# A change to a kernel

A Trainium2 kernel in raw Bass. Each change is traced through the code before it is run; then its result is given, and at the end why.

## The inputs

From the reference program:

~~~python
D_MODEL = 1024
BATCH = 1
SEQ = 512
DEPTH = 1
GDN_HEADS = 8
GDN_DK = 128
GDN_DV = 128
GDN_CONV = 4
GDN_CHUNK = 64
FOX_HEADS = 8
FOX_DH = 128
FOX_BLOCK = 128
D_FF = 4 * D_MODEL
EPS = 1e-6
GDN_QK_W = GDN_HEADS * GDN_DK
GDN_V_W = GDN_HEADS * GDN_DV
FOX_W = FOX_HEADS * FOX_DH
IN_SPLITS = (GDN_QK_W, GDN_QK_W, GDN_V_W, GDN_V_W, GDN_HEADS, GDN_HEADS,
             FOX_W, FOX_W, FOX_W, FOX_HEADS, D_MODEL, D_MODEL)
N_IN = sum(IN_SPLITS)
RET_HEADS = 4
RET_QK_DIM = 128
RET_V_DIM = 256
RET_CHUNK = 128
ATTN_Q_HEADS = 16
ATTN_KV_HEADS = 2
ATTN_HEAD_DIM = 64
WINDOW = 128
ATTN_BLOCK = 128
D_FF_2 = -(-8 * D_MODEL // (3 * 256)) * 256
ROPE_THETA = 10000.0
RET_QK = RET_HEADS * RET_QK_DIM
RET_V = RET_HEADS * RET_V_DIM
ATTN_Q = ATTN_Q_HEADS * ATTN_HEAD_DIM
ATTN_KV = ATTN_KV_HEADS * ATTN_HEAD_DIM
SPLITS = [RET_QK, RET_QK, RET_V, RET_V, ATTN_Q, ATTN_KV, ATTN_KV, D_MODEL, D_MODEL]
D_IN = sum(SPLITS)
_drawn_inputs = setup_inputs
def setup_inputs(seed=0):
    out = dict(first_inputs(seed))
    for name, value in second_inputs(seed + 1).items():
        if name != "x":
            out[name + "_2"] = value
    return out
def setup_inputs(seed=0):
    import zlib
    import numpy as np
    out = dict(_drawn_inputs(seed))
    spreads = {}
    factors = {'norm_mix_g': 3.9,
     'gdn_norm_g': 7.448,
     'fox_q_norm_g': 8.0,
     'fox_k_norm_g': 8.0,
     'norm_mlp_g': 2.804,
     'ln1_g_2': 5.96,
     'b_in_2': 3.689,
     'ret_norm_g_2': 24.643,
     'attn_sinks_2': 200.0,
     'ln2_g_2': 17.281,
     'lnf_g_2': 21.591}
    for name, (base, spread) in spreads.items():
        noise = np.random.default_rng([zlib.crc32(name.encode()), seed]).standard_normal(out[name].shape)
        drawn = base * np.exp(spread * noise) if base else spread * noise
        out[name] = __import__('jax').numpy.asarray(drawn.astype(out[name].dtype))
    for name, factor in factors.items():
        out[name] = (out[name] * factor).astype(out[name].dtype)
    return out
~~~

## The kernel

This version passes the check below. Parts that the changes do not touch are left out, as marked.

~~~python
from contextlib import ExitStack
import numpy as np
import concourse.bass as bass
from concourse import mybir
from concourse.alu_op_type import AluOpType as ALU
ACT = mybir.ActivationFunctionType
AX = mybir.AxisListType
F32 = mybir.dt.float32
F32R = mybir.dt.float32r
P = 128
T = 512
NT = T // P
D = 1024
# ... lines 14 to 25 stand in the diff
RET_HEADS = 4
FF2_TILES = 22
KiB = 1024
def slab_order():
# ... lines 30 to 32 left out
    fk, fv = fq + D, fq + 2 * D
# ... lines 34 to 67 left out
    def __init__(self, n, iters, before=None):
# ... lines 69 to 96 left out
def program(nc, dram, out):
    order = slab_order()
    ph_heads = Phase(7, HEADS)
    ph_gates = Phase(2 * AHEAD, 1, ph_heads)
# ... lines 101 to 108 left out
    ph_merge2 = Phase(4, KT - AHEAD2, ph_merge2a)
    ph_out2 = Phase(8, 1, ph_merge2)
    ph_ffn = Phase(24, 2, ph_out2)
# ... lines 112 to 117 stand in the diff
    assert ph_ffn_end.end == len(order)
    with ExitStack() as ctx:
        def at(name, shape, offset, dt=F32):
# ... lines 121 to 159 left out
        mhalf = small("minus_half", [P, 16])
# ... lines 161 to 167 left out
        ps = [ctx.enter_context(nc.psum_tensor(f"bank{n}", [P, T], F32)) for n in range(8)]
        bank_slab = ps[0:2]
        bA, bB, bC, bD, bE, bF = ps[2:8]
        sems = {}
        def sem(name):
            if name not in sems:
                sems[name] = ctx.enter_context(nc.semaphore(name))
            return sems[name]
# ... lines 176 to 178 left out
        def c4(ap):
            return ap.rearrange("p (n c) -> p n c", n=NT)
        def over_cols(ap):
# ... lines 182 to 189 stand in the diff
            if value is not None and not (isinstance(value, int) and value <= 0):
                eng.wait_ge(s, value)
        def load_slab(sp, ph, i, j):
            wait_slab(sp, s_lo, ph, i, j)
            s = ph.slot(j)
            src = dram["slabs"][bass.ds(ph.index(i, j), 1), :, :].rearrange("a p n -> (a p) n")
            sp.dma_start(raw[s][:].rearrange("p k c -> p (k c)"), src).then_inc(s_raw[s], 16)
# ... lines 197 to 209 left out
        def slab_products(pe, ph, i, j, bank, x_hi, x_lo, ks=range(KT), n_k=KT):
# ... lines 211 to 213 left out
            for k in ks:
# ... lines 215 to 217 left out
                mm = pe.matmul(bank, w_lo[s][:, k, :], x_hi[:, k, :], start=False, stop=last)
            if ks[-1] == n_k - 1:
                mm.then_inc(s_used, 1)
        Q_G, Q_LF, Q_LFPREV, Q_GCUM, Q_BETA, Q_EG, Q_EGL, Q_LFC = range(8)
        NQ = 8
        head = Bump(112 * KiB, 196 * KiB)
# ... lines 224 to 230 stand in the diff
        raw_z = head("raw_z", [P, T])
        cq, ck, cv, sz = [head(n, [P, T]) for n in ("cq", "ck", "cv", "silu_z")]
        ssq = head("square_sums", [P, 4, NT])
        S_Q, S_FQ, S_K, S_FK = range(4)
        ssc, rsc, root = head("ssc", [P, 3, NT]), head("rsc", [P, 3, NT]), head("root_powers", [P, 3, NT])
        R_K, R_FQ, R_FK = range(3)
        cols = head("cols", [P, 4, NT])
        C_W, C_NW, C_RFQ, C_VB = range(4)
        dec, q_eps = head("chunk_decay", [P, NT]), head("q_eps", [P, NT])
        e_g, qdec = head("exp_g", [P, T]), head("q_dec", [P, T])
        dt_, bdt, adt = head("decay", [P, T]), head("decay_b", [P, T]), head("tanh_kz", [P, T])
# ... lines 242 to 250 stand in the diff
        st, vn = head("state", [P, P]), head("v_new", [P, P])
        on = dt_
        fkt, fvt = [head(f"fox_{n}", [P, T]) for n in ("k", "v")]
        rows = head("g_and_cum_rows", [P, 2, T])
        g_line, cumr = rows[:, 0, :], rows[:, 1, :]
        sb_, pr, pt = head("logits", [P, T]), head("probs", [P, T]), head("probs_t", [P, T])
# ... lines 257 to 259 left out
        head.at = 183 * KiB
        rawq = [head(f"raw_qkv{n}", [P, 3 + T]) for n in range(3)]
        raw_fq, raw_fk, raw_fv = [head(f"raw_{n}", [P, T]) for n in ("fq", "fk", "fv")]
        gate_home = [at(f"gate_home{n}", [P, T], (176 + 2 * n) * KiB) for n in range(3)]
        gates_ahead = [g[:] for g in gate_home] + [q[:, 3:3 + T] for q in rawq] + [a_out[:], raw_fq[:]]
        pre = Bump(80 * KiB, 112 * KiB)
        x_tok = pre("x_tok", [P, NT, D])
# ... lines 267 to 281 stand in the diff
        LATE = {"cv0.0", "cv0.1", "cv0.2", "cv0.3", "cv1.0", "cv1.1", "cv1.2", "cv1.3", "cv2.0", "cv2.1", "cv2.2",
                "cv2.3", "th0", "th1", "th2", "sl0", "sl1", "sl2", "tq", "tfq", "tk", "tfk", "cola", "colh"}
# ... lines 284 to 379 left out
        def norm_pool_scale(pool, n):
            pool.wait_ge(sem("norm_ms"), n + 1)
            pool.tensor_tensor(r_col[:], ms_col[:], mhalf[:, 0:NT], ALU.pow).then_inc(sem("norm_pool"), 1)
        def norm_pe(pe, n):
# ... lines 384 to 386 left out
            for t in range(NT):
                q = slice(t * P, (t + 1) * P)
                mm = pe.matmul(bF[:, t:t + 1], sq_sum[:, q], ones[:, 0:1], start=True, stop=n != 4)
                if n == 4:
                    mm = pe.matmul(bF[:, t:t + 1], mtmp[1][:, q], ones[:, 0:1], start=False, stop=True)
            mm.then_inc(sem("norm_ps"), 1)
        def norm_pe_row(pe, n):
            pe.wait_ge(sem("norm_pool"), n + 1)
            for t in range(NT):
                mm = pe.transpose(bF[:, t * P:(t + 1) * P], r_col[:, t:t + 1].to_broadcast([P, P]), ident[:])
# ... lines 397 to 702 left out
        L_BANKS = [(bC, bD), (bE, bF)]
        def ret_pe(pe, tiles, transposes):
            def per_round(tokens, ph, i, c):
# ... lines 706 to 716 left out
                def tv():
# ... lines 718 to 728 left out
                def sp(n):
# ... lines 730 to 736 left out
                def ro():
# ... lines 738 to 740 left out
                    for n in range(NT):
                        q = slice(n * P, (n + 1) * P)
                        out_ = (bC, bD)[n // 2][:, (n % 2) * 2 * P:(n % 2 + 1) * 2 * P]
                        mm = pe.matmul(out_, sc_t[:, q], v_tok[:, n, :], start=True, stop=n == 0)
# ... lines 745 to 754 left out
                def logits(a_):
# ... lines 756 to 762 left out
                    for b in range(NT):
                        at_, k0 = 2 * P * (b % 2), max(b - 1, 0) * P
                        for u in range(2):
                            half = slice(64 * u, 64 * u + 64)
                            mm = pe.matmul(L_BANKS[u][b // 2][:, at_ + (P if b == 0 else 0):at_ + 2 * P],
# ... lines 768 to 771 left out
                def probs_t(u):
# ... lines 773 to 777 left out
                    for b in range(NT):
                        for w in range(1 if b == 0 else 0, 2):
                            mm = pe.transpose((bE, bF)[b // 2][:, (2 * (b % 2) + w) * P:(2 * (b % 2) + w + 1) * P],
# ... lines 781 to 783 left out
                def outs(u):
# ... lines 785 to 790 left out
                    for b in range(NT):
                        cols_ = slice((2 * b + u % 2) * 64, (2 * b + u % 2 + 1) * 64)
                        for w in range(1 if b == 0 else 0, 2):
                            val = v_heads[:, bass.ds(c // 2, 1), b - 1 + w, :].rearrange("p a d -> p (a d)")
                            mm = pe.matmul(bA[:, cols_], pt2[:, b, w * P:(w + 1) * P], val,
# ... lines 796 to 815 left out
        def ret_act(act):
# ... lines 817 to 821 left out
            def per_round(tokens, ph, i, c):
# ... lines 823 to 848 left out
                def tv():
# ... lines 850 to 889 left out
        def ret_dve(dve, step):
# ... lines 891 to 903 left out
            def per_round(tokens, ph, i, c):
# ... lines 905 to 964 left out
                def qd():
# ... lines 966 to 968 left out
                def sp(n):
# ... lines 970 to 1008 left out
                def logits(u):
# ... lines 1010 to 1013 left out
                    dst, bd = lg[u % 2], band[:].rearrange("p w c -> p (w c)")
# ... lines 1015 to 1025 left out
                def sums(u):
# ... lines 1027 to 1102 left out
        def ffn_act(act):
            def square(m):
                act.wait_ge(sem("h_new"), 3 * KT + m + 1)
                norm_act_square(act, 4, m)
# ... lines 1107 to 1198 left out
        def _(sp):
            h_view = dram["x_t"].rearrange("(k p) t -> p k t", p=P)
            sp.dma_start(gains[:], dram["gains"]).then_inc(sem("ld_gains"), 16)
            for n, name in enumerate(("ld_x_first", "ld_x")):
                sp.dma_start(h_res[:, 4 * n:4 * n + 4, :], h_view[:, 4 * n:4 * n + 4, :]).then_inc(sem(name), 16)
                sp.dma_start(raw[n][:].rearrange("p k c -> p (k c)"), dram["slabs"][n, :, :]).then_inc(s_raw[n], 16)
            for name, dst, src in (
# ... lines 1206 to 1208 left out
                sp.dma_start(dst, src).then_inc(sem(name), 16)
            sp.dma_start(x_tok[:], dram["x"].rearrange("(n p) d -> p n d", p=P)).then_inc(sem("ld_small"), 16)
            for j in range(2, ph_heads.n):
                s = ph_heads.slot(j)
                if j == SLOTS:
                    for dst, src in ((upper, "upper"), (conv_w, "conv_w"), (level_mask, "level_mask"),
                                     (neg_mask, "neg_mask")):
                        sp.dma_start(dst[:], dram[src]).then_inc(sem("ld_head"), 16)
# ... lines 1217 to 1222 stand in the diff
            for ph in phases:
                if ph is ph_mlp:
                    sp.wait_ge(sem("branch_taken"), 2 * KT + 1)
                    for name, dst in TAB2:
                        sp.dma_start(dst[:], dram[name]).then_inc(sem("ld_tab2"), 16)
                if ph is ph_out1:
                    sp.wait_ge(sem("merged"), 3 * AHEAD + 1)
                    sp.dma_start(h_res[:], h_view).then_inc(sem("ld_x"), 16)
                if ph is ph_ret:
                    sp.wait_ge(sem("u_lo"), 3 * KT)
                    sp.dma_start(h_store[:, :], h_res[:].rearrange("p k t -> p (k t)")).then_inc(sem("stored_h"), 16)
                start = 1 if ph is ph_heads else 0
                if ph.iters - start > 1:
                    with sp.Fori(start, ph.iters) as i:
# ... lines 1237 to 1246 stand in the diff
            sp.wait_ge(sem("stored"), 16 * KT)
        @block.tensor
        def _(pe):
            def tiles(out_, lhs, rhs, start=True, stop=True):
                for n in range(NT):
                    c = slice(n * P, (n + 1) * P)
                    mm = pe.matmul(out_[:, c], lhs[:, c], rhs[:, c], start=start, stop=stop)
                return mm
            def transposes(out_, in_, n=NT):
                for k in range(n):
                    c = slice(k * P, (k + 1) * P)
# ... lines 1258 to 1270 stand in the diff
                    bank = slab_bank(i, j)
                    if t == 0:
# ... lines 1273 to 1275 left out
                        elif i is not None:
                            pe.wait_ge(s_taken, ph_heads.index(i, j) - (1 if j == 0 else 2) + 1)
# ... lines 1278 to 1294 left out
                    transposes(bank, src).then_inc(sem("sq_ps"), 1)
                def gates0():
                    pe.wait_ge(sem("gate_w"), 2)
                    for k in range(KT):
                        for w, x in ((wg_hi, u_hi), (wg_hi, u_lo), (wg_lo, u_hi)):
                            mm = pe.matmul(bA[0:24, :], w[:, k, :], x[:, k, :],
                                           start=k == 0 and w is wg_hi and x is u_hi,
                                           stop=k == KT - 1 and w is wg_lo)
                    mm.then_inc(sem("setup_ps"), 1)
                def gates0t():
                    pe.wait_ge(sem("gate_row"), 1)
                    for n in range(NT):
                        mm = pe.transpose(bB[:, 24 * n:24 * n + 24], g_row[0:24, n * P:(n + 1) * P], ident[0:24, 0:24])
                    mm.then_inc(sem("setup_ps"), 1)
# ... lines 1309 to 1319 left out
                def rows_of(bank, col):
                    for n in range(NT):
                        mm = pe.transpose(bank[:, n * P:(n + 1) * P], col[:, n:n + 1].to_broadcast([P, P]), ident[:])
                    return mm
                def gates3():
                    pe.wait_ge(sem("gl_cols"), 1)
                    pe.transpose(bA[0:2 * HEADS * NT, 0:P], gl_cols[:], ident[:]).then_inc(sem("gl_ps"), 1)
                def fr():
                    pe.wait_ge(sem("rsc"), c + 1)
                    rows_of(bE, rsc[:, R_FK, :]).then_inc(sem("fk_row_ps"), 1)
                def fvt_():
                    pe.wait_ge(s_taken, 7 * c + 6)
                    transposes(bC, raw_fv).then_inc(sem("fvt_ps"), 1)
                def tv():
                    pe.wait_ge(sem("fvt"), c + 1)
                    transposes(bC, cv).then_inc(sem("v_ps"), 1)
                def kk():
                    pe.wait_ge(sem("decay_b"), c + 1)
                    tiles(bA, ck, ck).then_inc(sem("kk_ps"), 1)
                def qk():
                    pe.wait_ge(sem("dif"), c + 1)
# ... lines 1341 to 1376 stand in the diff
                def rec(n):
                    c_ = slice(n * P, (n + 1) * P)
                    if n == 0:
# ... lines 1380 to 1382 left out
                        pe.matmul(bB[:, 0:P], kd[:, c_], vp[:, c_], start=True, stop=True).then_inc(sem("s_ps"), 1)
                        return
                    pe.wait_ge(sem("s_new"), 3 * c + n)
                    pe.matmul(bA[:, 0:P], kp[:, c_], st[:], start=True, stop=True).then_inc(sem("vn_ps"), 1)
                    pe.matmul(bC[:, c_], qdec[:, c_], st[:], start=True, stop=False)
                def rec_v(n):
                    c_ = slice(n * P, (n + 1) * P)
                    pe.wait_ge(sem("v_new"), 3 * c + n)
                    mm = pe.matmul(bC[:, c_], att[:, c_], vn[:], start=False, stop=True)
                    if n < NT - 1:
                        pe.matmul(bB[:, 0:P], kd[:, c_], vn[:], start=True, stop=True).then_inc(sem("s_ps"), 1)
                    else:
                        mm.then_inc(sem("o_ps"), 1)
                def ot():
                    pe.wait_ge(sem("o_scaled"), c + 1)
                    transposes(bA, on).then_inc(sem("o_t_ps"), 1)
                def logits(i_):
                    w = (i_ + 1) * P
                    if i_ == 0:
                        pe.wait_ge(sem("fk"), c + 1)
# ... lines 1403 to 1411 left out
                def outs(i_):
# ... lines 1413 to 1415 left out
                    for j in range(i_ + 1):
                        mm = pe.matmul(bF[:, i_ * P:(i_ + 1) * P], fvt[:, j * P:(j + 1) * P], pt[:, j * P:(j + 1) * P],
                                       start=j == 0, stop=j == i_)
                    if i_ == NT - 1:
                        mm.then_inc(sem("fo_ps"), 1)
                stages = {"gates0": gates0, "gates0t": gates0t, "gates2": gates2, "nrow": lambda: norm_pe_row(pe, 0),
                          "gates3": gates3, "fr": fr,
# ... lines 1423 to 1429 stand in the diff
                    stages[f"r{n}"] = lambda n=n: rec(n)
                    if n > 0:
# ... lines 1432 to 1439 left out
        def _(act):
# ... lines 1441 to 1450 left out
            def head_round(tokens, i, c):
# ... lines 1452 to 1455 left out
                def gates0t():
                    act.wait_ge(sem("setup_ps"), 1)
                    act.copy(g_row[0:24, :], bA[0:24, :]).then_inc(sem("gate_row"), 1)
                def gates1():
                    act.wait_ge(sem("setup_dve"), 2)
                    act.activation(e2[:], e2[:], ACT.Exp).then_inc(sem("act_step"), 1)
                    act.wait_ge(sem("act_step"), 1)
                    act.activation(sp2[:], e2[:], ACT.Ln, bias=1.0).then_inc(sem("setup_act"), 1)
# ... lines 1464 to 1470 left out
                def gates3():
                    n_rows = 2 * HEADS * NT
                    act.wait_ge(sem("gl_ps"), 1)
                    act.copy(gl_rows[0:n_rows, :], bA[0:n_rows, 0:P]).then_inc(sem("gl_rows"), 1)
                    act.wait_ge(sem("gl_rows"), 1)
                    act.dma_start(row_store[:, :], gl_rows[0:n_rows, :]).then_inc(sem("rows_stored"), 16)
                def gates4():
                    act.wait_ge(sem("rows_stored"), 16)
                    act.dma_start(rows[:], row_view[0:1, :, :].to_broadcast([P, 2, T])).then_inc(sem("rows_landed"), 16)
# ... lines 1480 to 1493 left out
                    act.wait_ge(sem("sq_ps"), 4 * i + x + 1)
# ... lines 1495 to 1498 left out
                def fvt_():
                    act.wait_ge(sem("fvt_ps"), c + 1)
                    act.copy(fvt[:], bC[:]).then_inc(sem("fvt"), 1)
                def eg():
                    act.wait_ge(sem("dif"), c + 1)
                    act.activation(e_g[:], g_line, ACT.Exp).then_inc(sem("eg"), 1)
                def dif():
# ... lines 1506 to 1513 stand in the diff
                    for n in range(NT):
                        ins = act.activation(vp[:, n * P:(n + 1) * P], bA[:, n * P:(n + 1) * P], ACT.Copy,
                                             scale=cols[:, C_W, n:n + 1])
                    ins.then_inc(sem("val"), 1)
                def osq():
# ... lines 1519 to 1538 left out
                def nsq():
# ... lines 1540 to 1543 left out
                stages = {"gates0t": gates0t, "gates1": gates1, "gates2": gates2, "nsq": nsq, "gates3": gates3, "gates4": gates4, "eg": eg, "dif": dif,
                          "fvt": fvt_, "vk": vk, "osq": osq}
                for x, tok in enumerate(("tq", "tfq", "tk", "tfk")):
# ... lines 1547 to 1553 stand in the diff
                    stages[f"T{n}"] = lambda n=n: probs_t(n)
                    stages[f"O{n}"] = lambda n=n: outs(n)
# ... lines 1556 to 1558 left out
            head_rounds(act, head_round)
            after_heads_act(act)
        @block.vector
# ... lines 1562 to 1567 stand in the diff
            dve.wait_ge(sem("ld_small"), 80)
            step(dve.tensor_scalar(head_gain[:, 0:1], head_gain[:, 0:1], 0.5, None, ALU.mult))
            step(dve.tensor_tensor(head_gain[:, 2:3], head_gain[:, 2:3], head_gain[:, 1:2], ALU.mult))
            dve.wait_ge(sem("gate_w"), 1)
            dve.tensor_tensor(wg_lo[:], w_gates[:], wg_hi[:].bitcast(F32), ALU.subtract).then_inc(sem("gate_w"), 1)
# ... lines 1573 to 1575 left out
            def head_round(tokens, i, c):
# ... lines 1577 to 1618 left out
                def gates2():
# ... lines 1620 to 1622 left out
                    dve.tensor_copy(gl_cols[:], bB[:, 0:2 * HEADS * NT]).then_inc(sem("gl_cols"), 1)
                    dve.tensor_copy(table[:, :, Q_LFC, :],
                                    bB[:, HEADS * NT:2 * HEADS * NT].rearrange("p (h n) -> p h n", n=NT))
                    dve.tensor_tensor(gtot[:], bC[:, 0:HEADS * NT].rearrange("p (h n) -> p h n", n=NT),
                                      table[:, :, Q_GCUM, :], ALU.subtract).then_inc(sem("setup_dve"), 1)
# ... lines 1628 to 1651 left out
                def cola():
# ... lines 1653 to 1662 left out
                def colb():
# ... lines 1664 to 1672 left out
                def dif():
# ... lines 1674 to 1679 left out
                    ins.then_inc(sem("dif"), 1)
                def bd():
# ... lines 1682 to 1684 left out
                def dm():
                    step(dve.tensor_tensor(c4(dt_[:]), c4(dt_[:]), over_tiles(upper[:]), ALU.mult))
                def qd():
                    dve.wait_ge(sem("eg"), c + 1)
                    dve.tensor_scalar(dec[:], e_g[:, P - 1:T:P], 1.0, None, ALU.mult)
                    step(dve.tensor_tensor(qdec[:], e_g[:], cq[:], ALU.mult))
                def fk():
                    dve.wait_ge(sem("fk_row_ps"), c + 1)
                    dve.scalar_tensor_tensor(out=fkt[:], in0=raw_fk[:], scalar=head_gain[:, 2:3], in1=bE[:],
                                             op0=ALU.mult, op1=ALU.mult).then_inc(sem("fk"), 1)
                def kpd():
                    dve.wait_ge(sem("sq_ps"), 4 * c + S_K + 1)
                    dve.tensor_tensor(c4(kp[:]), c4(bF[:]), over_cols(h_small[:, Q_EG, :]), ALU.mult)
                    dve.tensor_tensor(c4(kd[:]), c4(bF[:]), over_cols(h_small[:, Q_EGL, :]), ALU.mult)\
                        .then_inc(sem("k_rhs"), 1)
                def vp_():
                    dve.wait_ge(sem("v_ps"), c + 1)
                    dve.tensor_tensor(c4(vp[:]), c4(bC[:]), over_cols(cols[:, C_VB, :]), ALU.mult)\
                        .then_inc(sem("v_rhs"), 1)
# ... lines 1704 to 1736 stand in the diff
                        dve.tensor_scalar(c4(zf[0:HB, :])[:, :, HB:P], c4(bC[0:HB, 0:HW]), -1.0, None, ALU.mult)\
                            .then_inc(sem("z_new"), 1)
                def vk():
                    dve.wait_ge(sem("val_kc_ps"), 2 * c + 2)
                    dve.tensor_copy(kp[:], bB[:]).then_inc(sem("kc"), 1)
# ... lines 1742 to 1751 left out
                def rec_v(n):
                    dve.wait_ge(sem("s_ps"), 3 * c + n + 1)
                    dve.scalar_tensor_tensor(out=st[:], in0=st[:], scalar=dec[:, n:n + 1], in1=bB[:, 0:P],
                                             op0=ALU.mult, op1=ALU.add).then_inc(sem("s_new"), 1)
                def osq():
                    dve.wait_ge(sem("osum"), c + 1)
                    dve.scalar_tensor_tensor(out=osc[:], in0=osum[:], scalar=1.0 / P, in1=q_eps[:], op0=ALU.mult,
                                             op1=ALU.add).then_inc(sem("osc"), 1)
                def on_():
                    dve.wait_ge(sem("ors"), c + 1)
                    dve.tensor_tensor(c4(on[:]), c4(bC[:]), over_cols(ors[:]), ALU.mult).then_inc(sem("o_scaled"), 1)
# ... lines 1763 to 1775 left out
                def probs(i_):
                    w = (i_ + 1) * P
                    dve.wait_ge(sem("exp"), 4 * c + i_ + 1)
                    step(dve.reciprocal(rsum[:, i_:i_ + 1], lsum[:, i_:i_ + 1]))
                    dve.tensor_scalar(pr[:, 0:w], pr[:, 0:w], rsum[:, i_:i_ + 1], None, ALU.mult)\
# ... lines 1781 to 1787 stand in the diff
                for x in range(4):
                    stages[f"sl{x}"] = lambda x=x: silu(x)
# ... lines 1790 to 1796 stand in the diff
                    if 0 < n < NT - 1:
                        stages[f"v{n}"] = lambda n=n: rec_v(n)
# ... lines 1799 to 1803 left out
                else:
                    assert step.n == DVE_STEPS - (LATE_STEPS if ph is ph_gates else 0), step.n
            head_rounds(dve, head_round)
            step.straight(round0_end[0] + HEADS * DVE_STEPS - LATE_STEPS)
# ... lines 1808 to 1817 stand in the diff
                ph, ph_i = (ph_gates, 0) if isinstance(i, int) and i == HEADS else (ph_heads, i)
                def slab(j, t):
                    if t == 0:
                        split_lo(pool, ph, ph_i, j + LEAD)
# ... lines 1822 to 1842 stand in the diff
    return nc
def slabs_of(weights):
    order = slab_order()
    out = np.zeros((len(order), P, KT, P), np.float32)
    for n, (name, k0, nk, col) in enumerate(order):
        w = weights[name][k0 * P:(k0 + nk) * P, col:col + P]
        out[n, :, :nk, :] = w.reshape(nk, P, P).transpose(1, 0, 2)
# ... lines 1850 to 1857 stand in the diff
        half = d // 2
        inv = (f(10000.0) ** (-np.arange(half, dtype=f) / f(half))).astype(f)
        ang = (t[None, :] * inv[:, None]).astype(f)
        feature = np.arange(P) % d
        sign = np.where(feature < half, -1.0, 1.0)[:, None].astype(f)
# ... lines 1863 to 1871 left out
    return {
        "cos_r": cos_r, "sin_r": sin_r, "cos_a": cos_a, "sin_a": sin_a,
        "decay_t": decay_t.astype(f), "q_decay": np.broadcast_to(q_decay, (P, RET_HEADS, P)).astype(f),
        "k_decay": k_decay.astype(f),
        "band": np.stack([np.where(c > r, 0.0, -1e30), np.where(c <= r, 0.0, -1e30)], 1).astype(f),
# ... lines 1877 to 1883 stand in the diff
    w_in = inp["w_in"][0]
    g0 = 4 * D
    f0 = 4 * D + 16 + 3 * D
    gates = np.concatenate([w_in[:, g0:g0 + 16], w_in[:, f0:f0 + 8]], 1)
# ... lines 1888 to 1922 left out
~~~

## The check

Each version is built for the chip and then run in the instruction-level simulator with its race detector on. The run must end, and the outputs must be finite and agree with the reference within bounds. A version can fail by a data race, a semaphore race, a deadlock, NaN or inf, wrong values, a read of memory that it has not written, or a refusal by the build. The simulator fills memory that was never written with NaN and refuses most reads of bytes that still belong to an earlier tile. The race detector takes semaphore waits and drains, with what follows from them, as order. Queue order serves between TensorE's matmuls and transposes, except in the row-tile case below; on another engine it does not order a compute instruction's write after an earlier compute instruction's read, whatever the distance. It also counts as data races, when nothing orders them, two engines on one PSUM bank and 32-partition quadrant, reads included; two matmuls from different row tiles of one tiling mode into one bank and quadrant; and two Pool instructions in which different Q7 cores both read or both write the same 16 partitions, the cores being counted from each operand's start partition. A wait on an engine's compute instruction covers its earlier compute instructions. Most reads of SBUF or PSUM bytes last written under another tensor's name are refused, padding included.

## Change 1, to the kernel above

~~~diff
--- before.py
+++ after.py
@@ -14,12 +14,15 @@
 KT = D // P
 EPS = 1e-6
 HEADS = 8
-LEVELS = 7
+SB = 16
+SUBS = T // SB
+DIAG = SB * (SB + 1)
+LEVELS = (16, 32)
 HB, QB = 64, 32
 HW = NT * HB
 SCALE = float(P) ** -0.5
 SLOTS = 4
-DVE_STEPS, LATE_STEPS = 26, 10
+DVE_STEPS, LATE_STEPS = 38, 10
 LEAD = 2
 AHEAD, SPREAD = 4, 6
 AHEAD2 = 4
@@ -112,6 +115,12 @@
     ph_ffn_end = Phase(20, 1, ph_ffn)
     row_store = nc.dram_tensor("row_store", (2 * HEADS * NT, P), F32, kind="Internal").ap()
     row_view = row_store.rearrange("(a h n) t -> h a (n t)", a=2, h=HEADS)
+    pitch = (P // SB) * SB * (P + 1)
+    a_store, z_store = [nc.dram_tensor(f"{x}_blocks_store", (NT * pitch,), F32, kind="Internal").ap() for x in "az"]
+    def tiles_in(store):
+        return store.rearrange("(n x) -> n x", n=NT)[:, 0:P * P].rearrange("n (p c) -> p n c", p=P)
+    def blocks_in(store):
+        return store.rearrange("(q x) -> q x", q=SUBS)[:, 0:SB * P].rearrange("q (i w) -> q i w", w=P)[:, :, 0:SB]
     h_store = nc.dram_tensor("residual_store", (P, KT * T), F32, kind="Internal").ap()
     phases = [ph_heads, ph_gates, ph_merge0, ph_merge1, ph_out1, ph_mlp, ph_kv, ph_ret, ph_gates2, ph_merge2a, ph_merge2,
               ph_out2, ph_ffn, ph_ffn_end]
@@ -182,8 +191,6 @@
             return ap.unsqueeze(2).to_broadcast([P, NT, P])
         def over_tiles(ap):
             return ap.unsqueeze(1).to_broadcast([P, NT, P])
-        def half_tiles(ap):
-            return ap.unsqueeze(1).to_broadcast([P, NT, HB])
         def wait_slab(eng, s, ph, i, j):
             back = ph.back(j)
             value = None if back is None else ph.index(i, j) - back + 1
@@ -224,7 +231,7 @@
         table = head("table", [P, HEADS, NQ, NT])
         conv_w = head("conv_w", [P, HEADS, 12])
         upper = head("upper", [P, P])
-        level_mask = head("level_mask", [P, LEVELS, HB])
+        level_mask = head("level_mask", [P, len(LEVELS), P])
         neg_mask = head("neg_mask", [P, P])
         h_small = head("h_small", [P, NQ, NT])
         h_conv = head("h_conv", [P, 12])
@@ -242,9 +249,10 @@
         a_t, att = head("a_t", [P, T]), head("attn_t", [P, T])
         junk = head("squares", [P, T])
         kp, kd, vp = head("k_rhs", [P, T]), head("k_dec", [P, T]), head("v_rhs", [P, T])
-        a_c, a_off = a_t[:, 0:HW], a_t[:, HW:T]
-        a_levels, inv_prod = head("a_levels", [P, T]), head("inv_and_prod", [P, T])
-        atm = [a_levels[:, 0:HW], a_levels[:, HW:T]]
+        inv_prod = head("inv_and_prod", [P, T])
+        atm = [head(f"a_level{b}", [P, T]) for b in LEVELS]
+        sub_u, sub_z = [head(n, [SUBS, DIAG]) for n in ("blocks_u", "blocks_z")]
+        sub_p, sub_w = kp[0:SUBS, :], head("blocks_sums", [SUBS, 64])
         xi, yi = inv_prod[:, 0:HW], inv_prod[:, HW:T]
         zi, zf = head("inv_t", [P, HW]), head("inv_t_full", [P, T])
         th = [bdt, adt, bdt, adt]
@@ -267,15 +275,16 @@
         w_gates = pre("w_gates", [P, KT, 24])
         wg_hi, wg_lo = [pre(f"w_gates_{n}", [P, KT, 24], F32R) for n in ("hi", "lo")]
         g_row = pre("gates_row", [P, T])
+        zeros = pre("zeros", [P, T])
         gl_cols, gl_rows = pre("g_and_cum_cols", [P, 2 * HEADS * NT]), pre("g_and_cum_turned", [P, P])
         gate_rows = pre("gate_rows", [P, 3, HEADS])
         gt = pre("gates_tok", [P, NT, 24])
         y2, sp2, e2 = [pre(f"tok_{n}", [P, 2 * HEADS, NT]) for n in ("y", "softplus", "e")]
         t8, gtot = [pre(f"tok_{n}", [P, HEADS, NT]) for n in ("tanh", "gtot")]
-        ORDER = """fvt s0.0 dif s0.1 colb fr bd s0.2 eg fk s0.3 kk th3 s0.4 S0 s0.5 z0 s0.6 xt sl3 E0 s0.7 dm qk s1.0 Y1
-                   e0 s1.1 tv P0 s1.2 vp s1.3 s1.4 X1 kpd T0 S1 s1.5 E1 s1.6 Y2 qd P1 s1.7 O0 s2.0 X2 e1 T1 S2 s2.1
-                   E2 cv0.0 s2.2 Y3 O1 s2.3 cv0.1 P2 X3 s2.4 cv0.2 s2.5 Y4 T2 s2.6 S3 cv0.3 s2.7 X4 E3 s3.0 e2 O2 s3.1 Y5
-                   th0 P3 s3.2 cv1.0 s3.3 X5 T3 cv1.1 s3.4 sl0 s3.5 Y6 O3 cv1.2 s3.6 tq s3.7 X6 cv1.3 s4.0 e3 s4.1 vk
+        ORDER = """fvt s0.0 dif s0.1 colb fr bd s0.2 eg fk s0.3 kk th3 s0.4 S0 s0.5 am s0.6 sl3 E0 s0.7 dm qk s1.0
+                   e0 s1.1 tv P0 s1.2 vp zb s1.3 s1.4 kpd T0 S1 s1.5 E1 s1.6 qd P1 s1.7 O0 s2.0 e1 T1 S2 s2.1
+                   E2 cv0.0 s2.2 O1 s2.3 xt cv0.1 P2 s2.4 cv0.2 s2.5 Y0 T2 s2.6 S3 cv0.3 s2.7 X0 E3 s3.0 e2 O2 s3.1 Y1
+                   th0 P3 s3.2 cv1.0 s3.3 X1 T3 cv1.1 s3.4 sl0 s3.5 Y2 O3 cv1.2 s3.6 tq s3.7 X2 cv1.3 s4.0 e3 s4.1 vk
                    th1 s4.2 s4.3 r0 sl1 s4.4 r1 tfq s4.5 v1 cv2.0 s4.6 s4.7 r2 tk s5.0 v2 e4 s5.1 cv2.1 s5.2 r3 tfk
                    s5.3 v3 cv2.2 s5.4 osq cv2.3 s5.5 s5.6 s5.7 on th2 s6.0 e5 s6.1 ot sl2 s6.2 oa s6.3 cola s6.4 colh
                    s6.5 s6.6 s6.7 e6""".split()
@@ -1217,6 +1226,24 @@
                 if j >= SLOTS:
                     sp.wait_ge(s_lo, j - SLOTS + 1)
                 sp.dma_start(raw[s][:].rearrange("p k c -> p (k c)"), dram["slabs"][j, :, :]).then_inc(s_raw[s], 16)
+            def blocks_out(c):
+                sp.wait_ge(sem("masked"), c + 1)
+                sp.wait_ge(sem("blocks_moved"), 80 * c + 32)
+                sp.dma_start(tiles_in(a_store), c4(a_t[:])).then_inc(sem("blocks_moved"), 16)
+                sp.wait_ge(sem("blocks_moved"), 80 * c + 48)
+                sp.dma_start(sub_u[:, 0:SB * SB].rearrange("q (i j) -> q i j", j=SB), blocks_in(a_store))\
+                    .then_inc(sem("blocks_moved"), 16)
+            def blocks_back(c):
+                sp.wait_ge(sem("sub_z"), c + 1)
+                sp.dma_start(blocks_in(z_store), sub_z[:, 0:SB * SB].rearrange("q (i j) -> q i j", j=SB))\
+                    .then_inc(sem("blocks_moved"), 16)
+                sp.wait_ge(sem("blocks_moved"), 80 * c + 80)
+                for r in (0, HB):
+                    sp.dma_start(c4(zi[r:r + HB, :]), tiles_in(z_store)[r:r + HB, :, r:r + HB])\
+                        .then_inc(sem("blocks_moved"), 16)
+            sp.wait_ge(sem("mhalf"), 1)
+            sp.dma_start(z_store[0:P * T].rearrange("(p t) -> p t", t=T), zeros[:]).then_inc(sem("blocks_moved"), 16)
+            sp.dma_start(z_store[P * T:].rearrange("(p t) -> p t", t=T), zeros[0:1, :]).then_inc(sem("blocks_moved"), 16)
             def load_rows(i):
                 sp.wait_ge(sem("exp"), 4 * i)
                 sp.dma_start(rows[:], row_view[bass.ds(i, 1), :, :].to_broadcast([P, 2, T])).then_inc(sem("rows_landed"), 16)
@@ -1237,10 +1264,17 @@
                         for j in range(ph.n):
                             load_slab(sp, ph, i, j)
                             if ph is ph_heads and j == 5:
+                                blocks_out(i - 1)
+                            if ph is ph_heads and j == 6:
+                                blocks_back(i - 1)
                                 load_rows(i)
                 else:
                     for j in range(ph.n):
                         load_slab(sp, ph, start, j)
+                        if ph is ph_gates and j == 5:
+                            blocks_out(HEADS - 1)
+                        if ph is ph_gates and j == 6:
+                            blocks_back(HEADS - 1)
             for m in range(KT):
                 sp.wait_ge(sem("result"), m + 1)
                 sp.dma_start(out[m * P:(m + 1) * P, :], h_res[:, m, :]).then_inc(sem("stored"), 16)
@@ -1258,13 +1292,6 @@
                     mm = pe.transpose(out_[:, c], in_[:, c], ident[:])
                 return mm
             LO, HI = slice(0, HB), slice(HB, P)
-            def quads(out_, lhs, rhs):
-                pe.sem_inc(sem("level_begun"), 1)
-                for n in range(NT):
-                    c = slice(n * HB, (n + 1) * HB)
-                    for r in (LO, HI):
-                        mm = pe.matmul(out_[r, c], lhs[r, c], rhs[r, c], start=True, stop=True)
-                return mm
             def head_round(tokens, i, c):
                 ph, ph_i = (ph_gates, 0) if isinstance(i, int) and i == HEADS else (ph_heads, i)
                 def slab(j, t):
@@ -1341,36 +1368,36 @@
                     pe.wait_ge(sem("eg"), c + 1)
                     tiles(bB, ck, cq).then_inc(sem("qk_ps"), 1)
                 def level_y(l):
-                    if l < LEVELS - 1:
-                        pe.wait_ge(sem("atm"), 6 * c + l + 1)
-                    if l == 1:
-                        pe.wait_ge(sem("x0"), c + 1)
-                    else:
-                        pe.wait_ge(sem("x_new"), 5 * c + l - 1)
-                    if l < LEVELS - 1:
-                        quads(bA, atm[l % 2], xi).then_inc(sem("y_ps"), 1)
-                        return
+                    if l < len(LEVELS):
+                        pe.wait_ge(sem("atm"), 2 * c + l + 1)
+                    pe.wait_ge(sem("x_new"), 3 * c + l + 1)
                     pe.sem_inc(sem("level_begun"), 1)
                     for n in range(NT):
                         q = slice(n * HB, (n + 1) * HB)
-                        mm = pe.matmul(bA[HI, q], a_off[LO, q], xi[LO, q], start=True, stop=True)
+                        if l < len(LEVELS):
+                            for r in (LO, HI):
+                                mm = pe.matmul(bA[r, q], atm[l][r, n * P + r.start:n * P + r.stop], xi[r, q],
+                                               start=True, stop=True)
+                        else:
+                            mm = pe.matmul(bA[HI, q], a_t[LO, n * P + HB:(n + 1) * P], xi[LO, q], start=True, stop=True)
                     mm.then_inc(sem("y_ps"), 1)
                 def level_x(l):
-                    pe.wait_ge(sem("y"), 6 * c + l)
-                    if l == 1:
+                    pe.wait_ge(sem("y"), 3 * c + l + 1)
+                    if l == 0:
                         pe.wait_ge(sem("v_rhs"), c + 1)
-                    if l > 1:
-                        pe.wait_ge(sem("z_new"), 6 * c + l - 1)
-                    if l < LEVELS - 1:
-                        quads(bC, yi, zi).then_inc(sem("zy_ps"), 1)
-                        return
+                    else:
+                        pe.wait_ge(sem("z_new"), 3 * c + l)
                     pe.sem_inc(sem("level_begun"), 1)
                     for n in range(NT):
-                        mm = pe.matmul(bC[LO, n * HB:(n + 1) * HB], yi[HI, n * HB:(n + 1) * HB],
-                                       zf[HI, n * P + HB:(n + 1) * P], start=True, stop=True)
+                        q = slice(n * HB, (n + 1) * HB)
+                        if l < len(LEVELS):
+                            for r in (LO, HI):
+                                mm = pe.matmul(bC[r, q], yi[r, q], zi[r, q], start=True, stop=True)
+                        else:
+                            mm = pe.matmul(bC[LO, q], yi[HI, q], zf[HI, n * P + HB:(n + 1) * P], start=True, stop=True)
                     mm.then_inc(sem("zy_ps"), 1)
                 def vk():
-                    pe.wait_ge(sem("z_new"), 6 * c + 6)
+                    pe.wait_ge(sem("z_new"), 3 * c + 3)
                     pe.wait_ge(sem("setup_dve"), 1)
                     tiles(bA, zf, vp).then_inc(sem("val_kc_ps"), 1)
                     tiles(bB, kp, zf).then_inc(sem("val_kc_ps"), 1)
@@ -1423,7 +1450,7 @@
                           "fvt": fvt_, "tv": tv, "kk": kk, "qk": qk, "vk": vk, "ot": ot}
                 for x, tok in enumerate(("tq", "tfq", "tk", "tfk")):
                     stages[tok] = lambda x=x: square_t(x)
-                for l in range(1, LEVELS):
+                for l in range(len(LEVELS) + 1):
                     stages[f"Y{l}"] = lambda l=l: level_y(l)
                     stages[f"X{l}"] = lambda l=l: level_x(l)
                 for n in range(NT):
@@ -1506,8 +1533,8 @@
                     act.wait_ge(sem("dif"), c + 1)
                     act.activation(dt_[:], dt_[:], ACT.Exp).then_inc(sem("edif"), 1)
                 def level_y(l):
-                    act.wait_ge(sem("y_ps"), 6 * c + l)
-                    rows_ = slice(0, P) if l < LEVELS - 1 else slice(HB, P)
+                    act.wait_ge(sem("y_ps"), 3 * c + l + 1)
+                    rows_ = slice(0, P) if l < len(LEVELS) else slice(HB, P)
                     act.copy(yi[rows_, :], bA[rows_, 0:HW]).then_inc(sem("y"), 1)
                 def vk():
                     act.wait_ge(sem("val_kc_ps"), 2 * c + 1)
@@ -1547,7 +1574,7 @@
                     stages[tok] = lambda x=x: square_sums(x)
                 for x in range(4):
                     stages[f"th{x}"] = lambda x=x: tanh(x)
-                for l in range(1, LEVELS):
+                for l in range(len(LEVELS) + 1):
                     stages[f"Y{l}"] = lambda l=l: level_y(l)
                 for n in range(NT):
                     stages[f"E{n}"] = lambda n=n: probs(n)
@@ -1562,6 +1589,8 @@
         def _(dve):
             step = Steps(dve, sem("dve_step"))
             dve.memset(ones[:], 1.0)
+            step(dve.memset(sub_z[:], 0.0))
+            step(dve.memset(sub_z[:, 0:SB * SB:SB + 1], 1.0))
             dve.memset(c4(zf[HB:P, :])[:, :, 0:HB], 0.0).then_inc(sem("setup_dve"), 1)
             for k in range(KT):
                 part_lo(dve, 0, k)
@@ -1704,33 +1733,55 @@
                 def kk():
                     dve.wait_ge(sem("decay_b"), c + 1)
                     dve.wait_ge(sem("kk_ps"), c + 1)
-                    for out_, p0, c0 in ((a_c, 0, 0), (a_c, HB, HB), (a_off, 0, HB)):
-                        p_, c_ = slice(p0, p0 + HB), slice(c0, c0 + HB)
-                        ins = dve.tensor_tensor(c4(out_[p_, :]), c4(bA[p_, :])[:, :, c_], c4(bdt[p_, :])[:, :, c_],
-                                                ALU.mult)
-                    ins.then_inc(sem("masked"), 1)
+                    dve.tensor_tensor(a_t[:], bA[:], bdt[:], ALU.mult).then_inc(sem("masked"), 1)
                 def qk():
                     dve.wait_ge(sem("qk_ps"), c + 1)
                     dve.tensor_tensor(att[:], bB[:], dt_[:], ALU.mult).then_inc(sem("att"), 1)
-                def z0():
-                    dve.wait_ge(sem("atm"), 6 * c + 1)
-                    dve.tensor_tensor(c4(zi[:]), half_tiles(level_mask[:, LEVELS - 1, :]), c4(atm[0]), ALU.subtract)\
-                        .then_inc(sem("z0"), 1)
+                def zb():
+                    dve.wait_ge(sem("blocks_moved"), 80 * c + 64)
+                    one = "q (m x) -> q m x"
+                    step(dve.tensor_scalar(sub_z[:].rearrange(one, x=34)[:, :, 1:2], sub_u[:].rearrange(one, x=34)[:, :, 1:2],
+                                           -1.0, None, ALU.mult))
+                    for b in (2, 4, 8):
+                        m = SB // (2 * b)
+                        def square(x, at_):
+                            x = x[:].rearrange(one, m=m)[:, :, at_:at_ + SB * b]
+                            return x.rearrange("q m (i w) -> q m i w", w=SB)[:, :, :, 0:b]
+                        def flat(ap):
+                            return ap.rearrange("q m i k -> q (m i) k") if m == 1 else ap
+                        full = [SUBS, m, b, b, b]
+                        prod = sub_p[:, 0:m * b ** 3].rearrange("q (m i j k) -> q m i j k", m=m, i=b, j=b)
+                        sums = sub_w[:, 0:m * b * b].rearrange("q (m i j) -> q m i j", m=m, i=b)
+                        def product(left, right, out_, negate):
+                            for n in range(m):
+                                l_ = left[:, n].unsqueeze(2).to_broadcast([SUBS, b, b, b])
+                                r_ = right[:, n].rearrange("q k j -> q j k").unsqueeze(1).to_broadcast([SUBS, b, b, b])
+                                ins = dve.tensor_tensor(prod[:, n], l_, r_, ALU.mult)
+                            step(ins)
+                            for n in range(m):
+                                ins = dve.tensor_reduce(out_[:, n], prod[:, n], AX.X, ALU.add, negate=negate)
+                            return ins
+                        step(product(square(sub_u, b), square(sub_z, b * (SB + 1)), sums, False))
+                        ins = product(square(sub_z, 0), sums, square(sub_z, b), True)
+                        if b < 8:
+                            step(ins)
+                        else:
+                            ins.then_inc(sem("sub_z"), 1)
                 def xt():
-                    dve.wait_ge(sem("z0"), c + 1)
-                    dve.transpose(xi, zi[:]).then_inc(sem("x0"), 1)
+                    dve.wait_ge(sem("blocks_moved"), 80 * c + 112)
+                    dve.transpose(xi, zi[:]).then_inc(sem("x_new"), 1)
                 def level_x(l):
-                    dve.wait_ge(sem("zy_ps"), 6 * c + l)
-                    if l < LEVELS - 2:
+                    dve.wait_ge(sem("zy_ps"), 3 * c + l + 1)
+                    if l == 0:
                         dve.tensor_tensor(zi[:], zi[:], bC[:, 0:HW], ALU.subtract).then_inc(sem("z_new"), 1)
-                        dve.wait_ge(sem("z_new"), 6 * c + l)
+                        dve.wait_ge(sem("z_new"), 3 * c + 1)
                         dve.transpose(xi, zi[:]).then_inc(sem("x_new"), 1)
-                    elif l == LEVELS - 2:
+                    elif l == 1:
                         for r in (HB, 0):
                             ins = dve.tensor_tensor(c4(zf[r:r + HB, :])[:, :, r:r + HB], c4(zi[r:r + HB, :]),
                                                     c4(bC[r:r + HB, 0:HW]), ALU.subtract)
                         ins.then_inc(sem("z_new"), 1)
-                        dve.wait_ge(sem("z_new"), 6 * c + l)
+                        dve.wait_ge(sem("z_new"), 3 * c + 2)
                         dve.transpose(c4(xi[QB:HB, :])[:, :, 0:QB], c4(zf[0:QB, :])[:, :, QB:HB])\
                             .then_inc(sem("x_new"), 1)
                     else:
@@ -1781,7 +1832,7 @@
                         .then_inc(sem("probs"), 1)
                 stages = {"nsq": lambda: norm_dve(dve, 0), "nrc": lambda: norm_dve_row(dve, 0),
                           "gates1": gates1, "gates2": gates2, "cola": cola, "colb": colb, "colh": colh, "dif": dif,
-                          "bd": bd, "dm": dm, "qd": qd, "fk": fk, "kpd": kpd, "vp": vp_, "kk": kk, "qk": qk, "z0": z0,
+                          "bd": bd, "dm": dm, "qd": qd, "fk": fk, "kpd": kpd, "vp": vp_, "kk": kk, "qk": qk, "zb": zb,
                           "xt": xt, "vk": vk, "osq": osq, "on": on_, "oa": oa}
                 for k in range(KT):
                     stages[f"br{k}"] = lambda k=k: branch_lo(dve, 0, k)
@@ -1790,7 +1841,7 @@
                 for x in range(3):
                     for w in range(4):
                         stages[f"cv{x}.{w}"] = lambda x=x, w=w: conv(x, w)
-                for l in range(1, LEVELS):
+                for l in range(len(LEVELS) + 1):
                     stages[f"X{l}"] = lambda l=l: level_x(l)
                 for n in range(NT):
                     stages[f"r{n}"] = lambda n=n: rec(n)
@@ -1808,10 +1859,11 @@
             after_heads_dve(dve, step)
         @block.gpsimd
         def _(pool):
+            pool.memset(zeros[:], 0.0).then_inc(sem("mhalf"), 1)
             pool.memset(mhalf[:], -0.5).then_inc(sem("mhalf"), 1)
             pool.memset(root[:, R_K, :], 0.5).then_inc(sem("mhalf"), 1)
             pool.memset(root[:, R_FQ:, :], -0.5).then_inc(sem("mhalf"), 1)
-            pool.wait_ge(sem("mhalf"), 3)
+            pool.wait_ge(sem("mhalf"), 4)
             for j in range(LEAD):
                 split_lo(pool, ph_heads, 0, j)
             def head_round(tokens, i, c):
@@ -1822,21 +1874,15 @@
                 def cols_():
                     pool.wait_ge(sem("ssc"), i + 1)
                     pool.tensor_tensor(rsc[:], ssc[:], root[:], ALU.pow).then_inc(sem("rsc"), 1)
-                def level(l):
-                    if l == 0:
-                        pool.wait_ge(sem("masked"), c + 1)
-                    elif l == 2:
-                        pool.wait_ge(sem("z0"), c + 1)
-                    elif l > 2:
-                        pool.wait_ge(sem("y_ps"), 6 * c + l - 2)
-                    pool.tensor_tensor(c4(atm[l % 2]), c4(a_c), half_tiles(level_mask[:, l, :]), ALU.mult)\
-                        .then_inc(sem("atm"), 1)
+                def levels():
+                    pool.wait_ge(sem("masked"), c + 1)
+                    for l in range(len(LEVELS)):
+                        pool.tensor_tensor(c4(atm[l][:]), c4(a_t[:]), over_tiles(level_mask[:, l, :]), ALU.mult)\
+                            .then_inc(sem("atm"), 1)
                 def osq():
                     pool.wait_ge(sem("osc"), c + 1)
                     pool.tensor_tensor(ors[:], osc[:], mhalf[:, 0:NT], ALU.pow).then_inc(sem("ors"), 1)
-                stages = {"nsq": lambda: norm_pool_scale(pool, 0), "cola": cols_, "osq": osq, "z0": lambda: (level(0), level(1))}
-                for l in range(2, LEVELS - 1):
-                    stages[f"Y{l - 1}"] = lambda l=l: level(l)
+                stages = {"nsq": lambda: norm_pool_scale(pool, 0), "cola": cols_, "osq": osq, "am": levels}
                 run(tokens, stages, slab, None)
             head_rounds(pool, head_round)
             after_heads_pool(pool)
@@ -1850,8 +1896,7 @@
     return out.reshape(len(out), P, KT * P)
 def constants():
     r, c = np.arange(P)[:, None], np.arange(P)[None, :]
-    masks = [((c // b) % 2 == 1) & ((r // b) % 2 == 0) & (r // (2 * b) == c // (2 * b))
-             for b in (2 ** l for l in range(LEVELS - 1))] + [r == c]
+    masks = [((c // b) % 2 == 1) & ((r // b) % 2 == 0) & (r // (2 * b) == c // (2 * b)) for b in LEVELS]
     f = np.float32
     t = np.arange(T, dtype=f)
     def rotary(d):
@@ -1877,7 +1922,7 @@
         "ident": np.eye(P, dtype=f),
         "upper": (r <= c).astype(f),
         "neg_mask": np.where(c <= r, 0.0, -1e30).astype(f),
-        "level_mask": np.stack([np.concatenate([m[:HB, :HB], m[:HB, :HB]]) for m in masks], 1).astype(f),
+        "level_mask": np.stack(masks, 1).astype(f),
     }
 def arrays_of(inp):
     inp = {k: np.asarray(v) for k, v in inp.items()}
~~~

### Trace

1. Hunks in order.
 - Constants: SB=16, SUBS=32, DIAG=272, LEVELS=(16,32), DVE_STEPS 26→38.
 - DRAM: `a_store`, `z_store`, views `tiles_in`, `blocks_in`. `half_tiles` goes.
 - SBUF: `level_mask` [P,2,P]; two [P,T] `atm`; `sub_u`, `sub_z`, `sub_w`; `sub_p` aliases `kp[0:32]`; `zeros` in `pre`.
 - ORDER: adds `am`, `zb`, `Y0..2`, `X0..2`; moves `xt`.
 - SP: `blocks_out`, `blocks_back`, zero fill, `load_rows` moved to j==6; semaphore `blocks_moved`.
 - PE, ACT: levels count 3 per head on bA, bC.
 - DVE: `kk` is one product; `z0` becomes `zb`; `xt`, `level_x` recounted; `sub_z` memsets.
 - Pool: `zeros` memset, `mhalf` wait 4, one `levels` stage. Host masks become [P,2,P].

2. DRAM geometry. pitch = 8·16·129 = 16512, total 66048. The fill writes P·T = 65536, then 512 as [1,512] from `zeros[0:1, :]`: all written. `blocks_in` steps 16512/8 = 2064 = 16·128+16, so block q starts at row 16q, column 16q of its tile, and a row is 128 words. The slice 0:2048 fits in 2064. The addresses are the diagonal blocks.

3. `blocks_moved`. The fill gives 32. Head 0: a store 48, `sub_u` load 64, z store 80, two `zi` loads 112. Head 3 starts at 272 and ends at 352; head 7 starts at 592 and ends at 672. Waits are 80c+32, +48, +64 (DVE), +80, +112 (DVE). Each wait is for the full sum of everything issued so far, so the skill's warning about two DMAs sharing one semaphore is met: no partial fill can pass it.

4. WAR on the DMA buffers. Does the `sub_u` load of head c overtake the reads of head c-1? SP already waited `sub_z` ≥ c in `blocks_back(c-1)`, and that increment is on the last DVE read. `zi` of head c: SP waits `sub_z` c+1, posted by DVE after X1 of c-1, which waited `zy_ps`; so the PE reads are over. `a_t`: DVE `kk` of c follows `xt` of c-1, which waited 80(c-1)+112. All closed by those lines.

5. Can SP stall the slab stream? In round i the j=5 load precedes `blocks_out(i-1)`, which needs `masked` from `kk` near s0.3; j=6 precedes `blocks_back`, which needs `zb` after s1.2. The slabs multiplied before then are already loaded, and `load_rows` waits `exp` as before. No cycle shows.

6. `zb` indices. The first op touches 34m+1, m=0..7: element (2m,2m+1). For b=2, x=68: blocks at 0, 2, 34, with 34+32=66≤68. For b=8, x=272: blocks at 0, 8, 136, with 136+128=264≤272; the last element actually read is 136+7·16+7=255, inside the 256 of a block. Product patterns have three free dims, as the three 3-D patterns of a tensor_tensor allow. `prod` takes 32, 128, 512 words of `kp`; `sums` 16, 32, 64 of 64. Values: Z12 = -Z11(U12 Z22), correct for the inverse. Steps: 1 + 4 + 4 + 3 = 12, which is 38-26.

7. Levels. `x_new`, `z_new`, `y_ps`, `y`, `zy_ps` get three per head; Y0, Y1, Y2 wait `x_new` 3c+1, 3c+2, 3c+3. X0 waits `v_rhs` c+1 before writing bC. Y0 waits `atm` 2c+1, which follows `masked`, so the DVE read of bA is over. LO and HI outputs lie in different quadrants. `vk` waits `z_new` 3c+3. Counts agree; a waiter on `level_begun`, if any, is not printed.

8. Space in `head`. Printed tensors: 3632 through `h_conv`; `raw_z` 2048; `cq..sz` 8192; small ones 304; `e_g`, `q_dec` 4096; decays 6144; `a_t`, `att` 4096; `junk` 2048; `kp,kd,vp` 6144; `inv_prod` 2048; `atm` 4096; `sub_u,sub_z` 2176; `sub_w` 256; `zi,zf` 3072; `st,vn` 1024; `fkt,fvt` 4096; `rows` 4096; `sb_,pr,pt` 6144. The sum is 63712 bytes. `gate_home0` starts 64 KiB = 65536 above 112 KiB, so at most 1824 bytes remain for the three lines left out. The deciding sizes are left out, so an overlap is possible but not shown.

9. `zeros`: Pool writes it first and posts `mhalf` 1; SP waits 1 before reading. Pool's own wait rises to 4. `pre` has about 25 of 32 KiB in use. Later writes on DVE into that region in round 1 and on follow the `blocks_moved` wait.

10. The alias `sub_p = kp[0:SUBS, :]`. The last earlier users of `kp` are the PE `rec` reads of head c-1, which DVE has waited out through that head's chain. Within `zb`, each write of `prod` follows reads: `step(product(...))` closes the first product's reduce before the second product overwrites `prod`, and `step(ins)` closes the second when b<8.
 For b=8 the last branch runs instead: `ins.then_inc(sem("sub_z"), 1)`. That final `tensor_reduce` reads all 512 words of `kp[0:32]`, and DVE itself does not wait on `sub_z`.

11. What writes `kp` next? ORDER gives `vp zb s1.3 s1.4 kpd`. `kpd` does `dve.wait_ge(sem("sq_ps"), 4 * c + S_K + 1)` and then writes `c4(kp[:])`, all 128 partitions. Does that wait imply the reduce is finished? `sq_ps` is posted by PE transposes for head c's squares, at token `tk` of the round before, so it was met long before `zb` of head c began. It carries nothing about `sub_z`.
 The first engine wait downstream of `sub_z` on DVE is `xt`, after s2.3, which is later than `kpd`.
 Before the change `kp` had no DVE reader in this place, so `kpd` needed no such wait.

12. Could queue order or the slab tokens serve? DVE's queue order does not order a write after an earlier read for the detector. The skill's VectorE page also says its pipeline drain is not a data-visibility fence, and asks for a semaphore between dependent ops. DVE's handling of s1.3 and s1.4 is left out; the printed Pool slab acts only at t==0, and neither token is t=0. Printed lines hold no other wait between the reduce and the write.

13. Weighing. Arithmetic, DMA counts and level counts close. Ranked first is the unordered DVE read of `kp[0:32]` in the b=8 reduce against the `kpd` write, present in the first head's round on every schedule unless an unseen slab stage waits. Second is the possible squeeze against `gate_home0`, which would also appear as unordered accesses. The forecast is a data race.

Verdict before the run: it fails with a data race (chance of passing: 27 in 100).

### Result

The version failed with a data race.

~~~text
RaceCondition: Single-core race (core 0)
WRITE(k_rhs_121) without proper synchronization with prior op READ(k_rhs_121) which is DVE instruction #116, but this WRITE is only synchronized with DVE instructions through #115.
Prior Instruction I-9469 : DVE TensorReduce wait:S[dve_step]>=R[DVE_tmp_9466] out=[dt.float32@blocks_z_128_set+8:[[272, 32], [16, 8], [1, 8]]] in=[dt.float32@k_rhs_121_set:[[512, 32], [8, 64], [1, 8]]] op=AluOpType.add axis=AxisListType.X negate=True  update:S[sub_z]++1
Current Instruction I-9473 : DVE TensorTensor wait:S[sq_ps]>=R[DVE_tmp_9470] out=[dt.float32@k_rhs_121_set:[[512, 128], [1, 512]]] in=[dt.float32@bank7_set:[[512, 128], [1, 512]], dt.float32@h_small_99_set+20:[[32, 128], [1, 4], [0, 128]]] op=AluOpType.mult 
~~~

## Trying a fix

Steps 10 and 11 found this: I-9469 is the b=8 `tensor_reduce` reading `k_rhs_121`, DVE #116; I-9473 is `kpd`, synchronized only through #115. `kpd` must wait for `sub_z` at `c + 1`. Other printed reuses of `kp`, `sub_u` and `sub_z` already have waits.

~~~diff
--- before.py
+++ after.py
@@ -1723,4 +1723,5 @@
                                              op0=ALU.mult, op1=ALU.mult).then_inc(sem("fk"), 1)
                 def kpd():
+                    dve.wait_ge(sem("sub_z"), c + 1)
                     dve.wait_ge(sem("sq_ps"), 4 * c + S_K + 1)
                     dve.tensor_tensor(c4(kp[:]), c4(bF[:]), over_cols(h_small[:, Q_EG, :]), ALU.mult)
~~~

`sub_z` rises once per head, on the final reduce, so `c + 1` orders that read before both writes in `kpd`. The increment comes from earlier in DVE's own queue, so no cycle arises, and neither `DVE_STEPS` nor any tile size changes. The remaining risk is a fault hidden behind this early stop, chiefly the room below `gate_home0`, which rests on left-out lines. Passing is the likelier outcome. Chance of passing: 73 in 100.

The patched version passed the check.

The run confirms the cause and the forecast; the patched version was not run on a chip. The patch cures the fault: the wait orders the reduce before both writes in `kpd`. "`kpd` must wait" is too strong, since a wait on `sub_z` at the end of `zb` would order the pair too. The forecast marks its doubt about left-out lines.

## Why change 1 failed

The check's rule decides: off TensorE, queue order does not order a compute instruction's write after an earlier compute instruction's read. Before the change no printed DVE read of `kp` stood ahead of `kpd`, so `kpd` needed no wait for one.

Whether a chip would be harmed is unclear. The Trainium skill's VectorE page calls the drain no data-visibility fence, but its measured hazards are reads after writes; this pair is the reverse.

The trace in hindsight. Steps 10 to 12 decided it, and the trace's forecast of a data race was right.

Step 4 is false in "that increment is on the last DVE read": for `sub_u` the last read is the first b=8 multiply, while the increment sits on the final reduce, which reads `kp`. Order still holds, since a wait covers earlier instructions.

Two slips change nothing. Step 1 says ORDER adds `Y0..2` and `X0..2`, but `Y1`, `Y2`, `X1` and `X2` stood there before; only `Y0` and `X0` are new, and `z0`, `Y3` to `Y6` and `X3` to `X6` go. Step 2's "row 16q, column 16q of its tile" holds only with q counted within its tile, that is q mod 8.

Step 12 overstates with "asks for a semaphore between dependent ops"; the page says so of same-engine read-after-write. Step 11 is wrong that `xt` holds the first wait downstream of `sub_z` on DVE: the `step` in `qd` comes earlier, and its wait covers the reduce too. It still comes after `kpd`, so the verdict stands.

Step 8's doubt rested on left-out lines; its 63712 bytes recount correctly as a plain sum of the printed sizes. The patched version keeps that layout and passes, so the squeeze of step 13 is no fault that the check finds. Step 13 also leaves out that an overlap could show as a refused read of bytes last written under another tensor's name. The message settles the left-out DVE slab stage: it supplied no order.

To carry over. When a change borrows an existing buffer as scratch, find that buffer's next writer, even on the same engine unless that is TensorE, and check that a wait or drain ahead of it covers the scratch's last read, especially where the last pass swaps a self-waiting step for a bare increment.
